# A change to a kernel

A Trainium2 kernel in raw Bass for eight cores. Each change is traced through the code before it is run; then its result is given, and at the end why.

## The inputs

From the reference program:

~~~python
D_MODEL = 1024
BATCH = 16
SEQ = 2048
DEPTH = 1
CONV_WIDTH = D_MODEL
CONV_KERNEL = 31
GLA_HEADS = 4
GLA_KEY_DIM = D_MODEL // 2
GLA_VAL_DIM = D_MODEL
GLA_DK = GLA_KEY_DIM // GLA_HEADS
GLA_DV = GLA_VAL_DIM // GLA_HEADS
GATE_RANK = 16
GATE_TEMP = 16.0
CHUNK = 64
EPS = 1e-6
IN_SIZES = (CONV_WIDTH, CONV_WIDTH, CONV_WIDTH,
            GLA_KEY_DIM, GLA_KEY_DIM, GLA_VAL_DIM, GATE_RANK, GLA_VAL_DIM,
            D_MODEL, D_MODEL)
IN_SPLITS = tuple(int(s) for s in np.cumsum(IN_SIZES)[:-1])
IN_WIDTH = int(sum(IN_SIZES))
kernel_name = "hybrid_conformer_conv_gla_gated_merge"
def setup_inputs(seed: int = 0) -> dict:
    key = jax.random.key(seed)
    ks = jax.random.split(key, 16)
    f32 = jnp.float32
    nrm = lambda k, shape, scale: jax.random.normal(k, shape, f32) * scale
    L = DEPTH
    return {
        "x": jax.random.normal(ks[0], (BATCH, SEQ, D_MODEL), f32),
        "norm_g": 1.0 + nrm(ks[1], (L, D_MODEL), 0.02),
        "w_in": nrm(ks[2], (L, D_MODEL, IN_WIDTH), D_MODEL ** -0.5),
        "conv_w": nrm(ks[3], (L, CONV_KERNEL, CONV_WIDTH), CONV_KERNEL ** -0.5),
        "conv_b": nrm(ks[4], (L, CONV_WIDTH), 0.02),
        "conv_ln_g": 1.0 + nrm(ks[5], (L, CONV_WIDTH), 0.02),
        "conv_ln_b": nrm(ks[6], (L, CONV_WIDTH), 0.02),
        "w_conv_out": nrm(ks[7], (L, CONV_WIDTH, D_MODEL), CONV_WIDTH ** -0.5),
        "gate_w2": nrm(ks[8], (L, GATE_RANK, GLA_KEY_DIM), GATE_RANK ** -0.5),
        "gate_b": nrm(ks[9], (L, GLA_KEY_DIM), 0.1),
        "gla_norm_g": 1.0 + nrm(ks[10], (L, GLA_DV), 0.02),
        "w_gla_out": nrm(ks[11], (L, GLA_VAL_DIM, D_MODEL), GLA_VAL_DIM ** -0.5),
        "w_out": nrm(ks[12], (L, D_MODEL, D_MODEL), D_MODEL ** -0.5),
        "final_g": 1.0 + nrm(ks[13], (D_MODEL,), 0.02),
    }
~~~

## The kernel

This version passes the check below. Parts that the changes do not touch are left out, as marked.

~~~python
import numpy as np
from contextlib import ExitStack
import concourse.bass as bass
import concourse.mybir as mybir
from concourse.bass_utils import run_bass_kernel_spmd
F32 = mybir.dt.float32
BF16 = mybir.dt.bfloat16
AF = mybir.ActivationFunctionType
ALU = mybir.AluOpType
ENGS = ("pe", "act", "dve", "pool", "sp")
D = 1024
SEQ = 2048
NCORE = 8
TOK_CORE = 4096
T = 512
NT = TOK_CORE // T
TPS = SEQ // T
EPS = 1e-6
NR = 18
KTAPS = 31
U_CG = lambda c: 2 * c
U_CV = lambda c: 2 * c + 1
U_V = lambda half: 16 + 4 * half
U_CONV = lambda c: 24 + c
U_Q = lambda h: 32 + h
U_K = lambda h: 36 + h
U_GR = lambda half: 40 + 4 * half
U_CZ = lambda c: 48 + c
U_MC = lambda c: 56 + c
U_WCO = lambda c: 64 if c == 0 else 63 + 3 * c
U_MG = lambda c: 65 if c == 0 else 64 + 3 * c
U_WGO = lambda c: 68 + 3 * c if c < 7 else 87
U_WO = lambda half: 88 + 4 * half
N_U = 96
class Buf:
    __slots__ = ("name", "w", "r")
    def __init__(self, name):
        self.name = name
        self.w = None
        self.r = {}
class Op:
    __slots__ = ("eng", "fn", "waits", "marked", "clock", "idx", "dma_sem", "dma_val")
class Sched:
    def __init__(self):
        self.prog = {e: [] for e in ENGS}
        self.clock = {e: {} for e in ENGS}
        self.dma_cnt = {}
        self._dma_clock = {}
        self.n_waits = 0
    def op(self, eng, fn, reads=(), writes=(), dma_sem=None):
        is_dma = dma_sem is not None
        deps = {}
        def add(tok, raw):
            if tok is None:
                return
            if tok[0] == "e" and tok[1] == eng and not is_dma and not raw and eng == "pe":
                return
            k = (tok[0], tok[1])
            if deps.get(k, -1) < tok[2]:
                deps[k] = tok[2]
        for b in reads:
            add(b.w, True)
        for b in writes:
            add(b.w, False)
            for kk, vv in b.r.items():
                add((kk[0], kk[1], vv), False)
        clk = self.clock[eng]
        o = Op()
        o.eng = eng
        o.fn = fn
        o.waits = []
        o.marked = False
        o.dma_sem = dma_sem
        o.idx = len(self.prog[eng])
        for k, v in deps.items():
            if clk.get(k, -1) >= v:
                continue
            o.waits.append((k, v))
            self.n_waits += 1
            if k[0] == "e":
                src = self.prog[k[1]][v]
                src.marked = True
                src_clock = src.clock
            else:
                src_clock = self._dma_clock[(k[1], v)]
            for kk, vv in src_clock.items():
                if clk.get(kk, -1) < vv:
                    clk[kk] = vv
            if clk.get(k, -1) < v:
                clk[k] = v
        if is_dma:
            val = self.dma_cnt.get(dma_sem, 0) + 16
            self.dma_cnt[dma_sem] = val
            o.dma_val = val
            tok = ("d", dma_sem, val)
            self._dma_clock[(dma_sem, val)] = dict(clk)
        else:
            tok = ("e", eng, o.idx)
        o.clock = dict(clk)
        self.prog[eng].append(o)
        for b in reads:
            b.r[(tok[0], tok[1])] = tok[2]
        for b in writes:
            b.w = tok
            b.r = {}
        return tok
    def finalize_counts(self):
        self.cnts = {}
        for e in ENGS:
            c = 0
            lst = []
            for o in self.prog[e]:
                if o.marked:
                    c += 1
                lst.append(c)
            self.cnts[e] = lst
# ... lines 117 to 130 left out
def build_nc(n_tiles=NT):
    nc = bass.Bass("TRN2", target_bir_lowering=False)
    x_d = nc.dram_tensor("x", [TOK_CORE, D], F32, kind="ExternalInput").ap()
    w_f = nc.dram_tensor("w", [N_U, 128, 1024], F32, kind="ExternalInput").ap()
    pp_d = nc.dram_tensor("pp", [128, 40], F32, kind="ExternalInput").ap()
    gw2_d = nc.dram_tensor("gw2", [128, 512], F32, kind="ExternalInput").ap()
    ng_d = nc.dram_tensor("ng", [D], F32, kind="ExternalInput").ap()
    fg_d = nc.dram_tensor("fg", [D], F32, kind="ExternalInput").ap()
    cst_d = nc.dram_tensor("cst", [128, 512], F32, kind="ExternalInput").ap()
    out_d = nc.dram_tensor("out", [TOK_CORE, D], F32, kind="ExternalOutput").ap()
    w_b = nc.dram_tensor("w_b", [N_U, 128, 1024], BF16, kind="Internal").ap()
    usc_t = nc.dram_tensor("usc", [4, 128, 544], BF16, kind="Internal")
    usc = usc_t.ap()
    S = Sched()
    dma_sem_names = []
    def newsem(name):
        dma_sem_names.append(name)
        return name
    with ExitStack() as es:
        def sb(name, shape, dt):
            return es.enter_context(nc.sbuf_tensor("sb_" + name, shape, dt))
        def ps(name, shape, dt):
            return es.enter_context(nc.psum_tensor("ps_" + name, shape, dt))
# ... lines 154 to 156 left out
        maskb = sb("maskb", [128, 128], BF16)
        onesb = sb("onesb", [128, 128], BF16)
        scanm = sb("scanm", [128, 512], BF16)
        Gn = sb("Gn", [128, D], F32)
        Gf = sb("Gf", [128, D], F32)
        pp = sb("pp", [128, 40], F32)
# ... lines 163 to 176 left out
        halo = sb("halo", [128, 8, 32], BF16)
        U1 = sb("U1", [128, 8, T], F32)
        sgr = sb("sgr", [128, 4, D], BF16)
        vT = sb("vT", [128, 4, D], BF16)
        yb = sb("yb", [128, 8, T], BF16)
        qs = sb("qs", [128, 4, T], BF16)
        ks = sb("ks", [128, 4, T], BF16)
        Tst = sb("Tst", [128, 4, 256], F32)
        Rbf = sb("Rbf", [128, 2, 4, 256], BF16)
        ssx = sb("ssx", [128, 16], F32)
        sso = sb("sso", [128, 4, 4], F32)
        tail = sb("tail", [128, 4], F32)
        gar = sb("gar", [128, 4, 4], F32)
        FP = sb("FP", [128, 10, 512], F32)
        HP = sb("HP", [128, 4, 512], BF16)
        junk = sb("junk", [128, 256], BF16)
        pb = [ps("pb%d" % i, [128, 512], F32) for i in range(6)]
        pb6 = ps("pb6", [128, 1024], BF16)
        pb7 = ps("pb7", [128, 512], F32)
        pb = pb + [pb6, pb7]
        eng_sems = {e: es.enter_context(nc.semaphore("s_" + e)) for e in ENGS}
        B = {}
        def mk(name, n=None):
            if n is None:
                B[name] = Buf(name)
            else:
                B[name] = [Buf("%s%d" % (name, i)) for i in range(n)]
        for nm in ["cst", "identb", "maskb", "onesb", "scanm", "Gn", "Gf", "pp", "gw2", "glr", "wglr",
                   "tail", "gar", "junk"]:
            mk(nm)
        mk("halo", 8); mk("ssx", 16); mk("sso", 4); mk("Tst", 4)
        mk("wn", NR); mk("xa", 2); mk("hb", 2); mk("hT", 2); mk("u", 4)
        mk("U1", 8); mk("aconv", 8); mk("sgr", 4); mk("vT", 4); mk("agla", 4); mk("yb", 8)
        mk("qs", 4); mk("ks", 4); mk("on", 2); mk("kts", 2); mk("atm", 2)
        mk("FP", 10); mk("HP", 4); mk("pb", 8)
        mk("w_b", N_U)
        mk("outdone", 4)
        B["Rbf"] = [[Buf("Rbf%d_%d" % (i, h)) for h in range(4)] for i in range(2)]
        B["u4"] = [[Buf("u4_%d_%d" % (i, g)) for g in range(4)] for i in range(8)]
        mk("usc", 4)
        PB = B["pb"]
        U4ALL = [b for l in B["u4"] for b in l]
        OVER = B["aconv"] + B["agla"] + B["on"] + B["kts"] + B["atm"]
        def handoff(srcs, dsts):
            for d in dsts:
                for s_ in srcs:
                    toks = dict(s_.r)
                    if s_.w is not None:
                        toks[(s_.w[0], s_.w[1])] = max(toks.get((s_.w[0], s_.w[1]), -1), s_.w[2])
                    for kk, vv in toks.items():
                        if d.r.get(kk, -1) < vv:
                            d.r[kk] = vv
# ... lines 229 to 232 left out
        S.op("sp", lambda e: e.dma_start(out=Gf[:], in_=fg_d.partition_broadcast(128)), writes=[B["Gf"]],
             dma_sem=newsem("c_gf"))
        S.op("pool", lambda e: e.dma_start(out=gw2[:], in_=gw2_d), writes=[B["gw2"]], dma_sem=newsem("c_gw"))
        cast_pos = [0]
        def issue_casts(upto, step=4):
            upto = min(upto, N_U)
            while cast_pos[0] < upto:
                a = cast_pos[0]
                b_ = min(a + step, upto)
                S.op("pool", lambda e, a=a, b_=b_: e.dma_start(out=w_b[a:b_], in_=w_f[a:b_]),
                     writes=B["w_b"][a:b_], dma_sem=newsem("cn%d" % a))
                cast_pos[0] = b_
# ... lines 245 to 247 left out
        S.op("dve", lambda e: e.tensor_scalar(out=pp[:, 32:36], in0=pp[:, 32:36], scalar1=-1.0, scalar2=0.0,
                                              op0=ALU.mult, op1=ALU.add), reads=[B["pp"]], writes=[B["pp"]])
        S.op("dve", lambda e: e.memset(scanm[:], 1.0), writes=[B["scanm"]])
        S.op("dve", lambda e: e.memset(scanm[:].rearrange("p (c t) -> p c t", c=4)[:, :, 0:1], 0.0),
             reads=[B["scanm"]], writes=[B["scanm"]])
        S.op("dve", lambda e: e.memset(u[:], 0.0), writes=B["u"])
        S.op("dve", lambda e: e.memset(onesb[:], 1.0), writes=[B["onesb"]])
        nar_sems = [newsem("wn%d" % i) for i in range(NR)]
        loaded = [0]
        n_total = n_tiles * N_U
        def ensure(g):
            lim = min(g, n_total)
            while loaded[0] < lim:
                m = loaded[0]
                slot = m % NR
                uid = m % N_U
                assert B["w_b"][uid].w is not None, ("cast not issued", uid)
                S.op("sp", lambda e, slot=slot, uid=uid: e.dma_start(out=wn[:, slot, :], in_=w_b[uid]),
                     reads=[B["w_b"][uid]], writes=[B["wn"][slot]], dma_sem=nar_sems[slot])
                loaded[0] += 1
        last = [-1]
        def units(t, uid, n):
            g = t * N_U + uid
            assert g == last[0] + 1, (uid, last[0] - t * N_U)
            last[0] = g + n - 1
            ensure(g + NR)
            return [(wn[:, (g + i) % NR, :], B["wn"][(g + i) % NR]) for i in range(n)]
        def unit(t, uid):
            return units(t, uid, 1)[0]
        pj = {"set": [0, 1], "i": 0}
        def set_pbanks(banks):
            pj["set"] = list(banks)
            pj["i"] = 0
        def next_pbank():
            pj["i"] = (pj["i"] + 1) % len(pj["set"])
            return pj["set"][pj["i"]]
        def proj_fm(t, uid, hbuf):
            wap, wbuf = unit(t, uid)
            bi = next_pbank()
            for kc in range(8):
                S.op("pe", lambda e, bi=bi, kc=kc, wap=wap: e.matmul(
                    pb[bi][:], lhsT=wap[:, kc * 128:(kc + 1) * 128], rhs=hT[:, hbuf, kc, :],
                    start=(kc == 0), stop=(kc == 7)),
                    reads=[wbuf, B["hT"][hbuf]], writes=[PB[bi]])
            return bi
        def proj_from(t, uid, src, srcbufs, perk=False):
            wap, wbuf = unit(t, uid)
            bi = next_pbank()
            for kc in range(8):
                S.op("pe", lambda e, bi=bi, kc=kc, wap=wap: e.matmul(
                    pb[bi][:], lhsT=wap[:, kc * 128:(kc + 1) * 128], rhs=src[:, kc, :],
                    start=(kc == 0), stop=(kc == 7)),
                    reads=[wbuf] + ([srcbufs[kc]] if perk else list(srcbufs)), writes=[PB[bi]])
            return bi
        xa_sems = [newsem("xa0"), newsem("xa1")]
        def pre_load(t, s):
            p = s % 2
            r0 = t * T + s * 128
            S.op("sp", lambda e, p=p, r0=r0: e.dma_start(out=xa[:, p, :], in_=x_d[r0:r0 + 128, :]),
                 writes=[B["xa"][p]], dma_sem=xa_sems[p])
        def pre_elem(t, s):
            p = s % 2
            col = (t * 4 + s) % 8
            S.op("act", lambda e, p=p, col=col: e.activation(
                out=hb[:, p, :], in_=xa[:, p, :], func=AF.Square, accum_out=ssx[:, col:col + 1]),
                reads=[B["xa"][p]], writes=[B["hb"][p], B["ssx"][col]])
            S.op("pool", lambda e, col=col: e.tensor_scalar(
                out=ssx[:, col:col + 1], in0=ssx[:, col:col + 1], scalar1=1.0 / D, scalar2=EPS,
                op0=ALU.mult, op1=ALU.add), reads=[B["ssx"][col]], writes=[B["ssx"][col]])
            S.op("pool", lambda e, col=col: e.tensor_tensor(
                out=ssx[:, col:col + 1], in0=ssx[:, col:col + 1], in1=pp[:, 26:27], op=ALU.pow),
                reads=[B["ssx"][col], B["pp"]], writes=[B["ssx"][col]])
            S.op("dve", lambda e, p=p, col=col: e.scalar_tensor_tensor(
                out=hb[:, p, :], in0=xa[:, p, :], scalar=ssx[:, col:col + 1], in1=Gn[:],
                op0=ALU.mult, op1=ALU.mult),
                reads=[B["xa"][p], B["ssx"][col], B["Gn"]], writes=[B["hb"][p]])
        def pre_pe(t, s):
            p = s % 2
            hbuf = t % 2
            for c in range(8):
                S.op("pe", lambda e, p=p, c=c: e.transpose(
                    out=pb6[:, c * 128:(c + 1) * 128], in_=hb[:, p, c * 128:(c + 1) * 128], identity=identb[:]),
                    reads=[B["hb"][p], B["identb"]], writes=[PB[6]])
            S.op("act", lambda e, hbuf=hbuf, s=s: e.activation(
                out=hT[:, hbuf, :, s * 128:(s + 1) * 128],
                in_=pb6[:].rearrange("p (c t) -> p c t", c=8), func=AF.Copy),
                reads=[PB[6]], writes=[B["hT"][hbuf]])
        xr_sems = [newsem("xr%d" % i) for i in range(4)]
        out_sems = [newsem("o%d" % i) for i in range(4)]
        u4_sems = [[newsem("u4s_%d_%d" % (i, g)) for g in range(4)] for i in range(8)]
        usc_sems = [newsem("usc%d" % i) for i in range(4)]
        MU, RS = 8, 9
        def glu(t, c):
            hbuf = t % 2
            ub = c % 4
            th = 8 + c % 2
            bg = proj_fm(t, U_CG(c), hbuf)
            S.op("act", lambda e, bg=bg, th=th: e.activation(out=FP[:, th, :], in_=pb[bg][:], func=AF.Tanh, scale=0.5),
                 reads=[PB[bg]], writes=[B["FP"][th]])
            bv = proj_fm(t, U_CV(c), hbuf)
            S.op("pool", lambda e, ub=ub, c=c: e.tensor_copy(out=u[:, ub, 0:30], in_=halo[:, c, 0:30]),
                 reads=[B["halo"][c]], writes=[B["u"][ub]])
            S.op("dve", lambda e, bv=bv, th=th, ub=ub: e.scalar_tensor_tensor(
                out=u[:, ub, 30:542], in0=FP[:, th, :], scalar=1.0, in1=pb[bv][:], op0=ALU.add, op1=ALU.mult),
                reads=[PB[bv], B["FP"][th]], writes=[B["u"][ub]])
            S.op("pool", lambda e, ub=ub, c=c: e.tensor_copy(out=halo[:, c, 0:30], in_=u[:, ub, 512:542]),
                 reads=[B["u"][ub]], writes=[B["halo"][c]])
            S.op("sp", lambda e, ub=ub: e.dma_start(out=usc[ub], in_=u[:, ub, :]),
                 reads=[B["u"][ub]], writes=[B["usc"][ub]], dma_sem=usc_sems[ub])
        def shift(c):
            ub = c % 4
            for g in range(4):
                src = bass.AP(usc_t, ub * 128 * 544 + g, [[544, 32], [32 * 544, 4], [1, 540]])
                S.op("sp", lambda e, c=c, g=g, src=src: e.dma_start(
                    out=u4[32 * g:32 * g + 32, c, :, 0:540], in_=src),
                    reads=[B["usc"][ub]], writes=[B["u4"][c][g]], dma_sem=u4_sems[c][g])
        def conv_mm(t, c):
            wap, wbuf = unit(t, U_CONV(c))
            cbk = c % 4
            for j in range(8):
                for b in range(4):
                    S.op("pe", lambda e, cbk=cbk, j=j, b=b, c=c, wap=wap: e.matmul(
                        pb[cbk][32 * b:32 * b + 32, :], lhsT=wap[:, b * 256 + j * 32:b * 256 + j * 32 + 32],
                        rhs=u4[:, c, b, 4 * j:4 * j + 512],
                        start=(j == 0), stop=(j == 7), tile_position=(0, 32 * b)),
                        reads=[wbuf] + B["u4"][c], writes=[PB[cbk]])
            S.op("act", lambda e, cbk=cbk, c=c: e.activation(
                out=U1[:, c, :], in_=pb[cbk][:], func=AF.Identity, scale=0.5, bias=pp[:, c:c + 1]),
                reads=[PB[cbk], B["pp"]], writes=[B["U1"][c]])
            vsq = 2 + c % 2
            S.op("act", lambda e, cbk=cbk, c=c, vsq=vsq: e.activation(
                out=HP[:, vsq, :], in_=pb[cbk][:], func=AF.Square, scale=0.5, bias=pp[:, c:c + 1]),
                reads=[PB[cbk], B["pp"]], writes=[B["HP"][vsq]])
            vbi = c % 2
            S.op("dve", lambda e, c=c, vbi=vbi: e.tensor_copy(out=HP[:, vbi, :], in_=U1[:, c, :]),
                 reads=[B["U1"][c]], writes=[B["HP"][vbi]])
        def conv_stat(c):
            for q, hp in ((4, c % 2), (5, 2 + c % 2)):
                for b in range(4):
                    S.op("pe", lambda e, hp=hp, c=c, b=b, q=q: e.matmul(
                        pb[q][32 * b:32 * b + 32, :], lhsT=onesb[:, 32 * b:32 * b + 32], rhs=HP[:, hp, :],
                        start=(c == 0), stop=(c == 7), tile_position=(0, 32 * b)),
                        reads=[B["onesb"], B["HP"][hp]], writes=[PB[q]])
        def conv_rstd():
            S.op("dve", lambda e: e.tensor_scalar(out=FP[:, MU, :], in0=pb[4][:], scalar1=1.0 / D, scalar2=0.0,
                                                  op0=ALU.mult, op1=ALU.add),
                 reads=[PB[4]], writes=[B["FP"][MU]])
            S.op("dve", lambda e: e.tensor_tensor(out=FP[:, RS, :], in0=FP[:, MU, :], in1=FP[:, MU, :], op=ALU.mult),
                 reads=[B["FP"][MU]], writes=[B["FP"][RS]])
            S.op("dve", lambda e: e.scalar_tensor_tensor(out=FP[:, RS, :], in0=pb[5][:], scalar=1.0 / D,
                                                         in1=FP[:, RS, :], op0=ALU.mult, op1=ALU.subtract),
                 reads=[PB[5], B["FP"][RS]], writes=[B["FP"][RS]])
            S.op("act", lambda e: e.activation(out=FP[:, RS, :], in_=FP[:, RS, :], func=AF.Ln, bias=pp[:, 30:31]),
                 reads=[B["FP"][RS], B["pp"]], writes=[B["FP"][RS]])
            S.op("act", lambda e: e.activation(out=FP[:, RS, :], in_=FP[:, RS, :], func=AF.Exp, scale=-0.5),
                 reads=[B["FP"][RS]], writes=[B["FP"][RS]])
        def ln(c):
            S.op("pool", lambda e, c=c: e.tensor_tensor(out=U1[:, c, :], in0=U1[:, c, :], in1=FP[:, MU, :],
                                                        op=ALU.subtract),
                 reads=[B["U1"][c], B["FP"][MU]], writes=[B["U1"][c]])
            S.op("dve", lambda e, c=c: e.tensor_tensor(out=U1[:, c, :], in0=U1[:, c, :], in1=FP[:, RS, :],
                                                       op=ALU.mult),
                 reads=[B["U1"][c], B["FP"][RS]], writes=[B["U1"][c]])
            S.op("act", lambda e, c=c: e.activation(out=U1[:, c, :], in_=U1[:, c, :], func=AF.Silu,
                                                    scale=pp[:, 8 + c:9 + c], bias=pp[:, 16 + c:17 + c]),
                 reads=[B["U1"][c], B["pp"]], writes=[B["U1"][c]])
        def cz(t, c):
            bz = proj_fm(t, U_CZ(c), t % 2)
            S.op("act", lambda e, bz=bz, c=c: e.activation(out=aconv[:, c, :], in_=pb[bz][:], func=AF.Silu),
                 reads=[PB[bz]], writes=[B["aconv"][c]])
            S.op("dve", lambda e, c=c: e.tensor_tensor(out=aconv[:, c, :], in0=U1[:, c, :], in1=aconv[:, c, :],
                                                       op=ALU.mult),
                 reads=[B["U1"][c], B["aconv"][c]], writes=[B["aconv"][c]])
        def mc(t, c):
            bm = proj_fm(t, U_MC(c), t % 2)
            S.op("act", lambda e, bm=bm, c=c: e.activation(out=yb[:, c, :], in_=pb[bm][:], func=AF.Tanh, scale=0.5),
                 reads=[PB[bm]], writes=[B["yb"][c]])
        def gate_in(t):
            hbuf = t % 2
            bi = next_pbank()
            S.op("pe", lambda e: e.drain())
            for kc in range(8):
                q = kc % 4
                S.op("pe", lambda e, bi=bi, kc=kc, q=q: e.matmul(
                    pb[bi][32 * q:32 * q + 32, :], lhsT=wglr[:, kc * 32:kc * 32 + 32], rhs=hT[:, hbuf, kc, :],
                    start=(kc < 4), stop=(kc >= 4), tile_position=(0, 32 * q)),
                    reads=[B["wglr"], B["hT"][hbuf]], writes=[PB[bi]])
            S.op("pe", lambda e: e.drain())
            S.op("act", lambda e, bi=bi: e.activation(out=glr[:], in_=pb[bi][:], func=AF.Copy),
                 reads=[PB[bi]], writes=[B["glr"]])
        def gate_z(t):
            for h in range(4):
                bi = next_pbank()
                S.op("pe", lambda e, bi=bi, h=h: e.matmul(pb[bi][:], lhsT=gw2[:, h * 128:(h + 1) * 128], rhs=glr[:],
                                                          start=True, stop=True),
                     reads=[B["glr"], B["gw2"]], writes=[PB[bi]])
                S.op("act", lambda e, bi=bi, h=h: e.activation(out=FP[:, 4 + h, :], in_=pb[bi][:], func=AF.Exp,
                                                               scale=-1.0, bias=pp[:, 32 + h:33 + h]),
                     reads=[PB[bi], B["pp"]], writes=[B["FP"][4 + h]])
            f4 = FP[:, 4:8, :].rearrange("p a t -> p (a t)")
            S.op("act", lambda e: e.activation(out=f4, in_=f4, func=AF.Ln, bias=1.0),
                 reads=B["FP"][4:8], writes=B["FP"][4:8])
# ... lines 450 to 454 left out
        def decay_scan(h):
            S.op("dve", lambda e: e.tensor_tensor_scan(
                out=FP[:, 4 + h, :], data0=scanm[:], data1=FP[:, 4 + h, :], initial=0.0, op0=ALU.mult, op1=ALU.add),
                reads=[F4[h], B["scanm"]], writes=[F4[h]])
        def decay_sub(h):
            a = slice(4 * h, 4 * h + 4)
            S.op("dve", lambda e: e.tensor_tensor(out=x3[:, a, :], in0=f3[:, a, :],
                                                  in1=f3[:, a, 63:64].to_broadcast([128, 4, 128]),
                                                  op=ALU.subtract), reads=[F4[h]], writes=[X4[h]])
        def decay_exp():
# ... lines 465 to 475 left out
            S.op("act", lambda e: e.activation(out=gar[:], in_=gar[:], func=AF.Exp, scale=-1.0 / 16.0),
                 reads=[B["gar"]], writes=[B["gar"]])
        def wide_tm(t, uid, dst, dstb, func, split):
            hbuf = t % 2
            half = (uid - (U_V(0) if split else U_GR(0))) // 4
            sl = units(t, uid, 4)
            for s in range(4):
                bi = next_pbank()
                for kc in range(8):
                    wap, wbuf = sl[kc // 2]
                    S.op("pe", lambda e, bi=bi, kc=kc, s=s, wap=wap: e.matmul(
                        pb[bi][:], lhsT=hT[:, hbuf, kc, s * 128:(s + 1) * 128],
                        rhs=wap[:, (kc % 2) * 512:(kc % 2) * 512 + 512], start=(kc == 0), stop=(kc == 7)),
                        reads=[wbuf, B["hT"][hbuf]], writes=[PB[bi]])
                if split and (half == 0 or s % 2 == 0):
                    S.op("dve", lambda e, bi=bi, s=s, half=half: e.tensor_copy(
                        out=dst[:, s, half * 512:(half + 1) * 512], in_=pb[bi][:]),
                        reads=[PB[bi]], writes=[dstb[s]])
                else:
                    S.op("act", lambda e, bi=bi, s=s, half=half: e.activation(
                        out=dst[:, s, half * 512:(half + 1) * 512], in_=pb[bi][:], func=func),
                        reads=[PB[bi]], writes=[dstb[s]])
        def qk(t, h):
            bq = proj_fm(t, U_Q(h) if h < 4 else U_K(h - 4), t % 2)
            if h < 4:
                S.op("dve", lambda e, bq=bq, h=h: e.scalar_tensor_tensor(
                    out=qs[:, h, :], in0=pb[bq][:], scalar=float(128 ** -0.5), in1=FP[:, h, :],
                    op0=ALU.mult, op1=ALU.mult), reads=[PB[bq], B["FP"][h]], writes=[B["qs"][h]])
            else:
                S.op("dve", lambda e, bq=bq, h=h: e.tensor_tensor(
                    out=ks[:, h - 4, :], in0=pb[bq][:], in1=FP[:, h, :], op=ALU.mult),
                    reads=[PB[bq], B["FP"][h]], writes=[B["ks"][h - 4]])
        def rbf(t, s):
            p = (t * 4 + s) % 2
            for h in range(4):
                S.op("pool", lambda e, p=p, h=h, s=s: e.tensor_scalar(
                    out=Rbf[:, p, h, :], in0=Tst[:, h, :], scalar1=gar[:, h, s:s + 1], scalar2=1.0,
                    op0=ALU.mult, op1=ALU.mult),
                    reads=[B["Tst"][h], B["gar"]], writes=[B["Rbf"][p][h]])
        def gla_a(t, s):
            cs = slice(s * 128, (s + 1) * 128)
            p = s % 2
            for h in range(4):
                S.op("pe", lambda e, h=h: e.matmul(pb[4][:, h * 128:(h + 1) * 128], lhsT=ks[:, h, cs],
                                                   rhs=qs[:, h, cs], start=True, stop=True),
                     reads=[B["ks"][h], B["qs"][h]], writes=[PB[4]])
            for h in range(4):
                S.op("pe", lambda e, h=h: e.transpose(out=pb6[:, h * 128:(h + 1) * 128], in_=ks[:, h, cs],
                                                      identity=identb[:]),
                     reads=[B["ks"][h], B["identb"]], writes=[PB[6]])
            S.op("dve", lambda e, p=p: e.tensor_tensor(
                out=atm[:, p, :].rearrange("p (h t) -> p h t", h=4), in0=pb[4][:].rearrange("p (h t) -> p h t", h=4),
                in1=maskb[:].unsqueeze(1).to_broadcast([128, 4, 128]), op=ALU.mult),
                reads=[PB[4], B["maskb"]], writes=[B["atm"][p]])
            S.op("act", lambda e, p=p: e.activation(out=kts[:, p, :], in_=pb6[:, 0:512], func=AF.Copy),
                 reads=[PB[6]], writes=[B["kts"][p]])
        def gla_b(t, s):
            cs = slice(s * 128, (s + 1) * 128)
            p = s % 2
            rp = (t * 4 + s) % 2
            for h in range(4):
                ob, oc = h // 2, (h % 2) * 256
                S.op("pe", lambda e, h=h, ob=ob, oc=oc: e.matmul(
                    pb[ob][:, oc:oc + 256], lhsT=atm[:, p, h * 128:(h + 1) * 128],
                    rhs=vT[:, s, h * 256:(h + 1) * 256], start=True, stop=False),
                    reads=[B["vT"][s], B["atm"][p]], writes=[PB[ob]])
                S.op("pe", lambda e, h=h, ob=ob, oc=oc: e.matmul(
                    pb[ob][:, oc:oc + 256], lhsT=qs[:, h, cs], rhs=Rbf[:, rp, h, :], start=False, stop=True),
                    reads=[B["Rbf"][rp][h], B["qs"][h]], writes=[PB[ob]])
            for h in range(4):
                kb, kc0 = 2 + h // 2, (h % 2) * 256
                S.op("pe", lambda e, h=h, kb=kb, kc0=kc0: e.matmul(
                    pb[kb][:, kc0:kc0 + 256], lhsT=kts[:, p, h * 128:(h + 1) * 128],
                    rhs=vT[:, s, h * 256:(h + 1) * 256], start=True, stop=True),
                    reads=[B["kts"][p], B["vT"][s]], writes=[PB[kb]])
            for h in range(4):
                kb, kc0 = 2 + h // 2, (h % 2) * 256
                S.op("dve", lambda e, h=h, kb=kb, kc0=kc0: e.scalar_tensor_tensor(
                    out=Tst[:, h, :], in0=Tst[:, h, :], scalar=gar[:, h, s:s + 1],
                    in1=pb[kb][:, kc0:kc0 + 256], op0=ALU.mult, op1=ALU.add),
                    reads=[B["Tst"][h], B["gar"], PB[kb]], writes=[B["Tst"][h]])
            if s < 3:
                rbf(t, s + 1)
            for h in range(4):
                ob, oc = h // 2, (h % 2) * 256
                S.op("act", lambda e, h=h, ob=ob, oc=oc: e.activation(
                    out=junk[:], in_=pb[ob][:, oc:oc + 256], func=AF.Square, accum_out=sso[:, s, h:h + 1]),
                    reads=[PB[ob]], writes=[B["junk"], B["sso"][s]])
            S.op("pool", lambda e: e.tensor_scalar(
                out=sso[:, s, :], in0=sso[:, s, :], scalar1=1.0 / 256, scalar2=EPS,
                op0=ALU.mult, op1=ALU.add), reads=[B["sso"][s]], writes=[B["sso"][s]])
            S.op("pool", lambda e: e.tensor_tensor(
                out=sso[:, s, :], in0=sso[:, s, :], in1=pp[:, 26:30], op=ALU.pow),
                reads=[B["sso"][s], B["pp"]], writes=[B["sso"][s]])
            for h in range(4):
                ob, oc = h // 2, (h % 2) * 256
                S.op("dve", lambda e, h=h, ob=ob, oc=oc: e.scalar_tensor_tensor(
                    out=on[:, p, h * 256:(h + 1) * 256], in0=pb[ob][:, oc:oc + 256], scalar=sso[:, s, h:h + 1],
                    in1=sgr[:, s, h * 256:(h + 1) * 256], op0=ALU.mult, op1=ALU.mult),
                    reads=[PB[ob], B["sso"][s], B["sgr"][s]], writes=[B["on"][p]])
        def gla_c(t, s):
            cs = slice(s * 128, (s + 1) * 128)
            p = s % 2
            for c in range(8):
                S.op("pe", lambda e, c=c: e.transpose(out=pb6[:, c * 128:(c + 1) * 128],
                                                      in_=on[:, p, c * 128:(c + 1) * 128], identity=identb[:]),
                     reads=[B["on"][p], B["identb"]], writes=[PB[6]])
            ov = pb6[:].rearrange("p (h c t) -> p h c t", h=4, c=2)
            av = agla[:, :, cs].rearrange("p (h c) t -> p h c t", c=2)
            for c2 in range(2):
                S.op("act", lambda e, c2=c2, ov=ov, av=av: e.activation(
                    out=av[:, :, c2, :], in_=ov[:, :, c2, :], func=AF.Copy, scale=pp[:, 24 + c2:25 + c2]),
                    reads=[PB[6], B["pp"]], writes=[B["agla"][s]])
        def u1v(s):
            return U1[:, 2 * s:2 * s + 2, :].rearrange("p a t -> p (a t)")
        def xr_load(t, s):
            r0 = t * T + s * 128
            S.op("sp", lambda e: e.dma_start(out=u1v(s), in_=x_d[r0:r0 + 128, :]),
                 writes=B["U1"][2 * s:2 * s + 2], dma_sem=xr_sems[s])
        def store(t, s):
            r0 = t * T + s * 128
            S.op("sp", lambda e: e.dma_start(out=out_d[r0:r0 + 128, :], in_=u1v(s)),
                 reads=B["U1"][2 * s:2 * s + 2], writes=[B["outdone"][s]], dma_sem=out_sems[s])
        def fin(t, s):
            col = 8 + (t * 4 + s) % 8
            ub = B["U1"][2 * s:2 * s + 2]
            hv = HP[:, 0:2, :].rearrange("p a t -> p (a t)")
            S.op("act", lambda e: e.activation(out=hv, in_=u1v(s), func=AF.Square, accum_out=ssx[:, col:col + 1]),
                 reads=ub, writes=[B["HP"][0], B["HP"][1], B["ssx"][col]])
            S.op("pool", lambda e: e.tensor_scalar(
                out=ssx[:, col:col + 1], in0=ssx[:, col:col + 1], scalar1=1.0 / D, scalar2=EPS,
                op0=ALU.mult, op1=ALU.add), reads=[B["ssx"][col]], writes=[B["ssx"][col]])
            S.op("pool", lambda e: e.tensor_tensor(
                out=ssx[:, col:col + 1], in0=ssx[:, col:col + 1], in1=pp[:, 26:27], op=ALU.pow),
                reads=[B["ssx"][col], B["pp"]], writes=[B["ssx"][col]])
            S.op("dve", lambda e: e.scalar_tensor_tensor(
                out=u1v(s), in0=u1v(s), scalar=ssx[:, col:col + 1], in1=Gf[:], op0=ALU.mult, op1=ALU.mult),
                reads=ub + [B["ssx"][col], B["Gf"]], writes=ub)
        def wout(t, more):
            def mm(bi, sl, s, kc):
                wap, wbuf = sl[kc // 2]
                S.op("pe", lambda e: e.matmul(
                    pb[bi][:], lhsT=yb[:, kc, s * 128:(s + 1) * 128],
                    rhs=wap[:, (kc % 2) * 512:(kc % 2) * 512 + 512], start=(kc == 0), stop=(kc == 7)),
                    reads=[wbuf, B["yb"][kc]], writes=[PB[bi]])
            def add(bi, half, s):
                ub = B["U1"][2 * s + half]
                S.op("dve", lambda e: e.scalar_tensor_tensor(
                    out=U1[:, 2 * s + half, :], in0=pb[bi][:], scalar=0.5, in1=U1[:, 2 * s + half, :],
                    op0=ALU.mult, op1=ALU.add), reads=[PB[bi], ub], writes=[ub])
            if more:
                gate_in(t + 1)
            sl = units(t, U_WO(0), 4)
            b01 = [next_pbank(), next_pbank()]
            for s in range(2):
                for kc in range(7):
                    mm(b01[s], sl, s, kc)
            for s in range(2):
                mm(b01[s], sl, s, 7)
                add(b01[s], 0, s)
            if more:
                gate_z(t + 1)
            for s in (2, 3):
                bi = next_pbank()
                for kc in range(8):
                    mm(bi, sl, s, kc)
                add(bi, 0, s)
            sl = units(t, U_WO(1), 4)
            for s in range(4):
                bi = next_pbank()
                for kc in range(8):
                    mm(bi, sl, s, kc)
                add(bi, 1, s)
                fin(t, s)
        def tile(t):
            hbuf = t % 2
            more = t + 1 < n_tiles
            if t % TPS == 0:
                S.op("pool", lambda e: e.memset(halo[:], 0.0), writes=B["halo"])
                S.op("pool", lambda e: e.memset(Tst[:], 0.0), writes=B["Tst"])
                S.op("pool", lambda e: e.memset(tail[:], 0.0), writes=[B["tail"]])
            handoff(OVER, U4ALL)
            set_pbanks([0, 1, 2, 3, 4, 5, 7])
            for c in range(8):
                if t == 0:
                    issue_casts(2 * c + 2 + NR + 8)
                glu(t, c)
                if c < 4:
                    decay_scan(c)
                else:
                    decay_sub(c - 4)
                if t > 0 and c in (0, 1, 2):
                    store(t - 1, c)
                    if c == 2:
                        store(t - 1, 3)
                if c >= 1:
                    shift(c - 1)
            if t == 0:
                issue_casts(N_U)
            decay_exp()
            shift(7)
            wide_tm(t, U_V(0), vT, B["vT"], AF.Copy, True)
            wide_tm(t, U_V(1), vT, B["vT"], AF.Copy, True)
            S.op("pe", lambda e: e.drain())
            for c in range(9):
                if c < 8:
                    conv_mm(t, c)
                if c >= 1:
                    conv_stat(c - 1)
            S.op("pe", lambda e: e.drain())
            handoff(U4ALL, OVER)
            conv_rstd()
            set_pbanks([0, 1, 2, 3, 7])
            for h in range(8):
                qk(t, h)
                if h < 4:
                    ln(h)
            rbf(t, 0)
            for c in range(4, 8):
                ln(c)
            wide_tm(t, U_GR(0), sgr, B["sgr"], AF.Silu, False)
            wide_tm(t, U_GR(1), sgr, B["sgr"], AF.Silu, False)
            set_pbanks([5, 7])
            nf = [0]
            def filler():
                i = nf[0]
                nf[0] += 1
                if i < 8:
                    cz(t, i)
                else:
                    mc(t, i - 8)
            for s in range(4):
                gla_a(t, s)
                filler()
                if s > 0:
                    gla_c(t, s - 1)
                gla_b(t, s)
                for _ in range(3):
                    filler()
                if more and s == 1:
                    pre_load(t + 1, 0)
                    pre_load(t + 1, 1)
                if s >= 2:
                    xr_load(t, 2 * s - 4)
                    xr_load(t, 2 * s - 3)
            set_pbanks([0, 1, 2, 3, 4, 5, 7])
            def g_wco(c):
                by = proj_from(t, U_WCO(c), aconv, B["aconv"], True)
                t1 = 2 + c % 2
                S.op("dve", lambda e, by=by, t1=t1, c=c: e.scalar_tensor_tensor(
                    out=FP[:, t1, :], in0=yb[:, c, :], scalar=1.0, in1=pb[by][:], op0=ALU.add, op1=ALU.mult),
                    reads=[PB[by], B["yb"][c]], writes=[B["FP"][t1]])
            def g_mg(c):
                bm = proj_fm(t, U_MG(c), hbuf)
                g2 = c % 2
                S.op("act", lambda e, bm=bm, g2=g2: e.activation(out=FP[:, g2, :], in_=pb[bm][:], func=AF.Tanh,
                                                                 scale=0.5),
                     reads=[PB[bm]], writes=[B["FP"][g2]])
            def g_wgo(c):
                by = proj_from(t, U_WGO(c), agla, B["agla"])
                g2, t1 = c % 2, 2 + c % 2
                S.op("dve", lambda e, by=by, g2=g2: e.scalar_tensor_tensor(
                    out=FP[:, g2, :], in0=FP[:, g2, :], scalar=1.0, in1=pb[by][:], op0=ALU.add, op1=ALU.mult),
                    reads=[PB[by], B["FP"][g2]], writes=[B["FP"][g2]])
                S.op("pool", lambda e, c=c, t1=t1, g2=g2: e.tensor_tensor(out=yb[:, c, :], in0=FP[:, t1, :],
                                                                          in1=FP[:, g2, :], op=ALU.add),
                     reads=[B["FP"][t1], B["FP"][g2]], writes=[B["yb"][c]])
            for c in range(8):
                g_wco(c)
                g_mg(c)
                if c == 0:
                    gla_c(t, 3)
                else:
                    g_wgo(c - 1)
                if more:
# ... lines 751 to 760 left out
        issue_casts(8, 2)
        for s_ in range(4):
            pre_elem(0, s_)
            if s_ < 2:
                pre_load(0, s_ + 2)
            pre_pe(0, s_)
        issue_casts(NR + 4)
        set_pbanks([0, 1, 2, 3, 4, 5, 7])
        gate_in(0)
        gate_z(0)
        for t in range(n_tiles):
            tile(t)
        for s_ in range(4):
            store(n_tiles - 1, s_)
        S.op("sp", None, reads=B["outdone"], writes=B["outdone"])
        S.finalize_counts()
        dma_sems = {n: es.enter_context(nc.semaphore(n)) for n in dma_sem_names}
        with nc.Block() as block:
            @block.tensor
            def _(e):
                S.replay("pe", e, eng_sems, dma_sems)
            @block.scalar
            def _(e):
                S.replay("act", e, eng_sems, dma_sems)
            @block.vector
            def _(e):
                S.replay("dve", e, eng_sems, dma_sems)
            @block.gpsimd
            def _(e):
                S.replay("pool", e, eng_sems, dma_sems)
            @block.sync
            def _(e):
                S.replay("sp", e, eng_sems, dma_sems)
    return nc, S
def _unit(W, col0, ncols, width):
    blk = np.zeros((1024, width), np.float32)
    blk[:, :ncols] = W[:, col0:col0 + ncols]
    return blk.reshape(8, 128, width).transpose(1, 0, 2).reshape(128, 8 * width)
# ... lines 799 to 824 left out
def _const_tables():
    j = np.arange(128)[:, None]
    i = np.arange(128)[None, :]
    ident = (j == i).astype(np.float32)
    le = (j <= i).astype(np.float32)
    return np.concatenate([ident, le], axis=1).astype(np.float32)
# ... lines 831 to 835 left out
    pp = np.zeros((128, 40), np.float32)
# ... lines 837 to 852 left out
def kernel(x, norm_g, w_in, conv_w, conv_b, conv_ln_g, conv_ln_b, w_conv_out,
           gate_w2, gate_b, gla_norm_g, w_gla_out, w_out, final_g):
    in_maps = _prep_inputs(x, norm_g, w_in, conv_w, conv_b, conv_ln_g, conv_ln_b, w_conv_out,
                           gate_w2, gate_b, gla_norm_g, w_gla_out, w_out, final_g)
    nc, _ = build_nc()
    res = run_bass_kernel_spmd(nc, in_maps, core_ids=list(range(NCORE)))
    out = np.stack([np.asarray(r["out"], dtype=np.float32) for r in res.results], axis=0)
    return out.reshape(16, SEQ, D)
~~~

## The check

Each version is built for the chip and then run in the instruction-level simulator with its race detector on. The run must end, and the outputs must be finite and agree with the reference within bounds. A version can fail by a data race, a semaphore race, a deadlock, NaN or inf, wrong values, a read of memory that it has not written, or a refusal by the build. The simulator fills memory that was never written with NaN and refuses most reads of bytes that still belong to an earlier tile. The race detector takes semaphore waits and drains, with what follows from them, as order. Queue order serves between TensorE's matmuls and transposes, except in the row-tile case below; on another engine it does not order a compute instruction's write after an earlier compute instruction's read, whatever the distance. It also counts as data races, when nothing orders them, two engines on one PSUM bank and 32-partition quadrant, reads included; two matmuls from different row tiles of one tiling mode into one bank and quadrant; and two Pool instructions in which different Q7 cores both read or both write the same 16 partitions, the cores being counted from each operand's start partition. A wait on an engine's compute instruction covers its earlier compute instructions. Most reads of SBUF or PSUM bytes last written under another tensor's name are refused, padding included.

## Change 1, to the kernel above

~~~diff
--- before.py
+++ after.py
@@ -190,6 +190,7 @@
         FP = sb("FP", [128, 10, 512], F32)
         HP = sb("HP", [128, 4, 512], BF16)
         junk = sb("junk", [128, 256], BF16)
+        sqb = sb("sqb", [128, 2, 512], F32)
         pb = [ps("pb%d" % i, [128, 512], F32) for i in range(6)]
         pb6 = ps("pb6", [128, 1024], BF16)
         pb7 = ps("pb7", [128, 512], F32)
@@ -208,7 +209,7 @@
         mk("wn", NR); mk("xa", 2); mk("hb", 2); mk("hT", 2); mk("u", 4)
         mk("U1", 8); mk("aconv", 8); mk("sgr", 4); mk("vT", 4); mk("agla", 4); mk("yb", 8)
         mk("qs", 4); mk("ks", 4); mk("on", 2); mk("kts", 2); mk("atm", 2)
-        mk("FP", 10); mk("HP", 4); mk("pb", 8)
+        mk("FP", 10); mk("sqb", 2); mk("HP", 4); mk("pb", 8)
         mk("w_b", N_U)
         mk("outdone", 4)
         B["Rbf"] = [[Buf("Rbf%d_%d" % (i, h)) for h in range(4)] for i in range(2)]
@@ -277,7 +278,7 @@
         pj = {"set": [0, 1], "i": 0}
         def set_pbanks(banks):
             pj["set"] = list(banks)
-            pj["i"] = 0
+            pj["i"] = -1
         def next_pbank():
             pj["i"] = (pj["i"] + 1) % len(pj["set"])
             return pj["set"][pj["i"]]
@@ -337,6 +338,8 @@
         u4_sems = [[newsem("u4s_%d_%d" % (i, g)) for g in range(4)] for i in range(8)]
         usc_sems = [newsem("usc%d" % i) for i in range(4)]
         MU, RS = 8, 9
+        S1, S2 = 8, 9
+        CBK = [0, 1, 2, 3, 5, 7]
         def glu(t, c):
             hbuf = t % 2
             ub = c % 4
@@ -363,7 +366,7 @@
                     reads=[B["usc"][ub]], writes=[B["u4"][c][g]], dma_sem=u4_sems[c][g])
         def conv_mm(t, c):
             wap, wbuf = unit(t, U_CONV(c))
-            cbk = c % 4
+            cbk = CBK[c % 6]
             for j in range(8):
                 for b in range(4):
                     S.op("pe", lambda e, cbk=cbk, j=j, b=b, c=c, wap=wap: e.matmul(
@@ -371,23 +374,30 @@
                         rhs=u4[:, c, b, 4 * j:4 * j + 512],
                         start=(j == 0), stop=(j == 7), tile_position=(0, 32 * b)),
                         reads=[wbuf] + B["u4"][c], writes=[PB[cbk]])
-            S.op("act", lambda e, cbk=cbk, c=c: e.activation(
-                out=U1[:, c, :], in_=pb[cbk][:], func=AF.Identity, scale=0.5, bias=pp[:, c:c + 1]),
+            sq, sqbuf = (FP[:, S2, :], B["FP"][S2]) if c == 0 else (sqb[:, c % 2, :], B["sqb"][c % 2])
+            S.op("dve", lambda e: e.tensor_scalar(
+                out=U1[:, c, :], in0=pb[cbk][:], scalar1=0.5, scalar2=pp[:, c:c + 1], op0=ALU.mult, op1=ALU.add),
                 reads=[PB[cbk], B["pp"]], writes=[B["U1"][c]])
-            vsq = 2 + c % 2
-            S.op("act", lambda e, cbk=cbk, c=c, vsq=vsq: e.activation(
-                out=HP[:, vsq, :], in_=pb[cbk][:], func=AF.Square, scale=0.5, bias=pp[:, c:c + 1]),
-                reads=[PB[cbk], B["pp"]], writes=[B["HP"][vsq]])
-            vbi = c % 2
-            S.op("dve", lambda e, c=c, vbi=vbi: e.tensor_copy(out=HP[:, vbi, :], in_=U1[:, c, :]),
-                 reads=[B["U1"][c]], writes=[B["HP"][vbi]])
-        def conv_stat(c):
-            for q, hp in ((4, c % 2), (5, 2 + c % 2)):
-                for b in range(4):
-                    S.op("pe", lambda e, hp=hp, c=c, b=b, q=q: e.matmul(
-                        pb[q][32 * b:32 * b + 32, :], lhsT=onesb[:, 32 * b:32 * b + 32], rhs=HP[:, hp, :],
-                        start=(c == 0), stop=(c == 7), tile_position=(0, 32 * b)),
-                        reads=[B["onesb"], B["HP"][hp]], writes=[PB[q]])
+            S.op("act", lambda e: e.activation(out=sq, in_=U1[:, c, :], func=AF.Square),
+                 reads=[B["U1"][c]], writes=[sqbuf])
+            if c >= 1:
+                a, abuf = (U1[:, 0, :], B["U1"][0]) if c == 1 else (FP[:, S1, :], B["FP"][S1])
+                S.op("dve", lambda e: e.tensor_tensor(out=FP[:, S1, :], in0=a, in1=U1[:, c, :], op=ALU.add),
+                     reads=[abuf, B["U1"][c]], writes=[B["FP"][S1]])
+                S.op("pool", lambda e: e.tensor_tensor(out=FP[:, S2, :], in0=FP[:, S2, :], in1=sq, op=ALU.add),
+                     reads=[B["FP"][S2], sqbuf], writes=[B["FP"][S2]])
+        def conv_stat():
+            for i, sl in ((0, S1), (1, S2)):
+                S.op("dve", lambda e, i=i, sl=sl: e.tensor_copy(out=HP[:, 2 * i, :], in_=FP[:, sl, :]),
+                     reads=[B["FP"][sl]], writes=[B["HP"][2 * i]])
+                S.op("dve", lambda e, i=i, sl=sl: e.tensor_tensor(out=HP[:, 2 * i + 1, :], in0=FP[:, sl, :],
+                                                                  in1=HP[:, 2 * i, :], op=ALU.subtract),
+                     reads=[B["FP"][sl], B["HP"][2 * i]], writes=[B["HP"][2 * i + 1]])
+            for i in range(2):
+                for k in range(2):
+                    S.op("pe", lambda e, i=i, k=k: e.matmul(pb[4 + i][:], lhsT=onesb[:], rhs=HP[:, 2 * i + k, :],
+                                                            start=(k == 0), stop=(k == 1)),
+                         reads=[B["onesb"], B["HP"][2 * i + k]], writes=[PB[4 + i]])
         def conv_rstd():
             S.op("dve", lambda e: e.tensor_scalar(out=FP[:, MU, :], in0=pb[4][:], scalar1=1.0 / D, scalar2=0.0,
                                                   op0=ALU.mult, op1=ALU.add),
@@ -567,6 +577,8 @@
             S.op("pool", lambda e: e.tensor_tensor(
                 out=sso[:, s, :], in0=sso[:, s, :], in1=pp[:, 26:30], op=ALU.pow),
                 reads=[B["sso"][s], B["pp"]], writes=[B["sso"][s]])
+        def gla_on(t, s):
+            p = s % 2
             for h in range(4):
                 ob, oc = h // 2, (h % 2) * 256
                 S.op("dve", lambda e, h=h, ob=ob, oc=oc: e.scalar_tensor_tensor(
@@ -608,6 +620,9 @@
             S.op("pool", lambda e: e.tensor_tensor(
                 out=ssx[:, col:col + 1], in0=ssx[:, col:col + 1], in1=pp[:, 26:27], op=ALU.pow),
                 reads=[B["ssx"][col], B["pp"]], writes=[B["ssx"][col]])
+        def fin_b(t, s):
+            col = 8 + (t * 4 + s) % 8
+            ub = B["U1"][2 * s:2 * s + 2]
             S.op("dve", lambda e: e.scalar_tensor_tensor(
                 out=u1v(s), in0=u1v(s), scalar=ssx[:, col:col + 1], in1=Gf[:], op0=ALU.mult, op1=ALU.mult),
                 reads=ub + [B["ssx"][col], B["Gf"]], writes=ub)
@@ -647,6 +662,8 @@
                     mm(bi, sl, s, kc)
                 add(bi, 1, s)
                 fin(t, s)
+                if s >= 2:
+                    fin_b(t, s - 2)
         def tile(t):
             hbuf = t % 2
             more = t + 1 < n_tiles
@@ -660,14 +677,14 @@
                 if t == 0:
                     issue_casts(2 * c + 2 + NR + 8)
                 glu(t, c)
+                if t > 0 and c < 2:
+                    fin_b(t - 1, 2 + c)
                 if c < 4:
                     decay_scan(c)
                 else:
                     decay_sub(c - 4)
-                if t > 0 and c in (0, 1, 2):
+                if t > 0 and c < 4:
                     store(t - 1, c)
-                    if c == 2:
-                        store(t - 1, 3)
                 if c >= 1:
                     shift(c - 1)
             if t == 0:
@@ -677,21 +694,21 @@
             wide_tm(t, U_V(0), vT, B["vT"], AF.Copy, True)
             wide_tm(t, U_V(1), vT, B["vT"], AF.Copy, True)
             S.op("pe", lambda e: e.drain())
-            for c in range(9):
-                if c < 8:
-                    conv_mm(t, c)
-                if c >= 1:
-                    conv_stat(c - 1)
+            for c in range(8):
+                conv_mm(t, c)
             S.op("pe", lambda e: e.drain())
             handoff(U4ALL, OVER)
-            conv_rstd()
-            set_pbanks([0, 1, 2, 3, 7])
+            set_pbanks([2, 3, 7, 0, 1])
             for h in range(8):
                 qk(t, h)
-                if h < 4:
-                    ln(h)
+                if h == 1:
+                    conv_stat()
+                if h == 2:
+                    conv_rstd()
+                if h >= 3:
+                    ln(h - 3)
             rbf(t, 0)
-            for c in range(4, 8):
+            for c in range(5, 8):
                 ln(c)
             wide_tm(t, U_GR(0), sgr, B["sgr"], AF.Silu, False)
             wide_tm(t, U_GR(1), sgr, B["sgr"], AF.Silu, False)
@@ -704,13 +721,18 @@
                     cz(t, i)
                 else:
                     mc(t, i - 8)
+            gla_a(t, 0)
+            filler()
             for s in range(4):
-                gla_a(t, s)
+                gla_b(t, s)
                 filler()
-                if s > 0:
-                    gla_c(t, s - 1)
-                gla_b(t, s)
-                for _ in range(3):
+                if s < 3:
+                    gla_a(t, s + 1)
+                gla_on(t, s)
+                filler()
+                filler()
+                if s < 3:
+                    gla_c(t, s)
                     filler()
                 if more and s == 1:
                     pre_load(t + 1, 0)
@@ -718,7 +740,7 @@
                 if s >= 2:
                     xr_load(t, 2 * s - 4)
                     xr_load(t, 2 * s - 3)
-            set_pbanks([0, 1, 2, 3, 4, 5, 7])
+            set_pbanks([5, 7, 4, 2, 3, 0, 1])
             def g_wco(c):
                 by = proj_from(t, U_WCO(c), aconv, B["aconv"], True)
                 t1 = 2 + c % 2
@@ -771,6 +793,8 @@
         for t in range(n_tiles):
             tile(t)
         for s_ in range(4):
+            if s_ >= 2:
+                fin_b(n_tiles - 1, s_)
             store(n_tiles - 1, s_)
         S.op("sp", None, reads=B["outdone"], writes=B["outdone"])
         S.finalize_counts()
~~~

### Trace

1. Hunks in order.
- New SBUF tensor `sqb` [128,2,512] F32, 4096 bytes per partition, with Bufs `sqb0`, `sqb1`.
- `set_pbanks` starts at -1, so the first bank handed out is entry 0 of the set.
- `S1, S2 = 8, 9` are the same FP slots as `MU, RS` and as `th` in `glu`; `CBK = [0,1,2,3,5,7]`.
- `conv_mm`: bank `CBK[c % 6]`, DVE evacuation into `U1`, ACT Square into `FP[9]` or `sqb`, DVE sum in `FP[8]`, Pool sum in `FP[9]`.
- `conv_stat`: bf16 high and low parts in `HP[0..3]`, two matmuls each into `pb[4]` and `pb[5]`.
- `gla_on` is split from `gla_b`; `fin_b` is split from `fin`.
- `wout` calls `fin_b(t, s-2)` for s = 2, 3; `tile` calls `fin_b(t-1, 2+c)` for c < 2 and `store(t-1, c)` for c < 4.
- Statistics move inside the `qk` loop, where `ln` now starts at h==3, banks [2,3,7,0,1].
- The GLA loop is reordered; the final bank set is [5,7,4,2,3,0,1].
- The tail adds `fin_b(n_tiles-1, 2)` and `(…, 3)`.

2. How order arises. `S.op` adds a wait on the last writer for each read, and on the last writer and all readers for each write. Only PE write-after-PE dependencies are skipped. Two reads of one Buf are not ordered. Each dependency points to an earlier issued op, so the waits form no cycle. The open questions are program-order dataflow, undeclared accesses, and two engines reading one PSUM bank. `replay`, `decay_exp`, the definitions of `x3`, `u4`, `aconv` and the end of `tile` are left out.

3. Space. Growth is 4096 bytes per partition. The shapes at lines 154-156 and 163-176 are left out, so the total cannot be formed.

4. `conv_mm` dataflow.
- c=0, bank 0: DVE writes `U1[0]` and ACT squares it into `FP[9]`.
- c=1, bank 1: the square goes to `sqb[1]`, DVE sets `FP[8] = U1[0] + U1[1]`, Pool sets `FP[9] += sqb[1]`.
- c=2, bank 2: `sqb[0]`, then `FP[8] += U1[2]`.
- c=4, 5 use banks 5 and 7; c=6, 7 use banks 0 and 1 with `sqb[0]`, `sqb[1]`.

Is `sqb` read before it is written? ACT's `writes=[sqbuf]` precedes Pool's `reads=[..., sqbuf]` in the same call, over all 512 columns. The rewrite at c+2 waits on Pool's read. The lambdas have no default arguments, but `c`, `cbk`, `sq` and `a` are locals of each call, bound once, so a late replay sees the right values. The earlier `th` readers of `FP[8]` and `FP[9]` (DVE in `glu`) sit in those Bufs' `r` and are waited on. PSUM now has a single reader here, DVE. Pool touches SBUF only, with every operand starting at partition 0. The DVE op takes one PSUM tensor, an immediate and an SBUF pointer scalar. The Trainium skill's page "PSUM — Partial Sum Buffer" allows one PSUM tensor input and does not count pointer scalars.

5. `conv_stat` against `conv_rstd`: do the aliased slots clash? At h==1 DVE copies `FP[8]` to `HP[0]`, forms `HP[1] = FP[8] - HP[0]`, and does likewise from `FP[9]` into `HP[2]`, `HP[3]`. At h==2 `conv_rstd` writes `FP[MU]` from `pb[4]`, after the matmuls that read `HP`, which follow those copies. It writes `FP[RS]` with a write-after-read wait on the DVE subtract. The all-ones `lhsT` sums 128 partitions of a sum over 8 chunks, which is 1024 channels and agrees with `1.0 / D`. High plus low carries more precision than one bf16 copy.

6. Banks 4 and 5. The `qk` set [2,3,7,0,1] gives h=0..7 the banks 2,3,7,0,1,2,3,7, never 4 or 5. `pb[5]` was read by DVE at c=4, and `writes=[PB[4 + i]]` waits for that read. Each group begins with `start=(k == 0)` over 128 partitions of its own bank, in banks 4 and 5 separately. The matmuls are full-array and come after the second `drain`. `ln(0..4)` at h=3..7 and `ln(5..7)` afterwards cover all eight chunks, all after `conv_rstd`. `qk` reads `FP[0..7]` only.

7. GLA loop counts. Fillers number 1 + 4+4+4 + 3 = 16, giving 8 `cz` and 8 `mc` in rising unit order, which meets the `units` assert. After s=0 five fillers have run, and after s=1 nine, so `cz(7)` has read `U1[7]` before `xr_load(t,0)`, `(t,1)` at s=2 and `xr_load(t,2)`, `(t,3)` at s=3 overwrite `U1`.

8. GLA parity.
- `gla_a(s+1)` writes `atm` and `kts` at parity (s+1)%2, after `gla_b(s)`, which reads parity s%2.
- On `pb6`, the transposes of `gla_c(s)` wait on ACT's `kts` copy, and those of the next `gla_a` wait on ACT's `agla` copies, all through `PB[6]`.
- `gla_on(s)` reads `pb[0]`, `pb[1]` before `gla_b(s+1)` rewrites them. Fillers use banks 5 and 7, and `gla_a` uses banks 4 and 6, so the outputs survive.
- `gla_c(0..2)` run in the loop, and `gla_c(3)` at c==0 of the last loop, after `gla_on(3)` and before `g_wgo(0)`.

9. Can ACT and DVE read `pb[ob]` together? The same PSUM page counts a read against a read in one bank and quadrant as a collision. `gla_on` reads `B["sso"][s]`, last written by the Pool `pow`. That op follows the Pool scale, which follows the fourth ACT Square, and a wait on that Square covers the earlier three. DVE therefore starts after all four ACT reads. Banks 2 and 3 are read only by the DVE `Tst` update.

10. Final bank set. `g_wco(0)` takes bank 5, `g_mg(0)` bank 7, `g_wco(1)` bank 4, `g_mg(1)` bank 2, `g_wgo(0)` bank 3, and then banks 0 and 1, whose writes wait on the DVE reads of `gla_on(3)`. Each projection's reader is issued inside the same function, so no bank is reissued before it is evacuated. In `wout`, `b01` holds two distinct banks.

11. `fin_b` and `store`. `col = 8 + (4t+s) % 8` gives columns 8..11 for t=0 and 12..15 for t=1. In `wout`, `fin_b(t,0)` and `fin_b(t,1)` follow their `fin`. In the next tile, c=0 issues `fin_b(t-1,2)` then `store(0)`; c=1 issues `fin_b(t-1,3)` then `store(1)`; c=2 and c=3 issue `store(2)` and `store(3)`. Every store follows its scaling. `pre_elem` uses columns 0..7 only. The tail repeats this for t=7. The DVE writes of `U1` in `conv_mm` wait on the store tokens.

12. Does `decay_sub` write into `U1` before a later store? `x3` is left out; `qk` reads `FP[h]` for h<4 as a decay factor. The first `decay_sub` is at c=4 and `store(t-1,3)` is at c=3, so every store is issued before it.

13. Weighing. No printed line shows a race, a cycle, an unwritten read or wrong arithmetic. The riskiest new access is `conv_rstd` overwriting `FP[8]` and `FP[9]`, which hold the sums. It is closed by `reads=[B["FP"][sl], ...]` in `conv_stat`, issued one step earlier. The remaining exposure is the 4 KiB of `sqb` against an SBUF total that cannot be formed from the printed lines. The forecast is a pass.

Verdict before the run: it passes the check (chance of passing: 77 in 100).

### Result

The version passed the check. It also gave the right result on a Trainium2 chip.

## Why change 1 passed

A near version failed with a data race:

~~~text
PsumBankConflict: PSUM bank conflict (core 0): DVE READ(ps_pb0) and the earlier Activation READ(ps_pb0) both use PSUM bank 0, partitions 0-31, and nothing orders them: the earlier instruction is Activation instruction #28 and engine DVE is only synchronized with Activation instructions through #26.
Prior Instruction I-10971 : ACT Activation out=[dt.float32@sb_FP_set+4608:[[5120, 128], [1, 512]]] in=[dt.float32@ps_pb0_set:[[512, 128], [1, 512]], dt.float32@sb_pp_set:[[40, 128], [1, 1]], 0.5, 0] func=ActivationFunctionType.Square  update:S[s_act]++1
[cut]
~~~

From that version to this one:

~~~diff
--- before.py
+++ after.py
@@ -376,10 +376,9 @@
                         reads=[wbuf] + B["u4"][c], writes=[PB[cbk]])
             sq, sqbuf = (FP[:, S2, :], B["FP"][S2]) if c == 0 else (sqb[:, c % 2, :], B["sqb"][c % 2])
-            S.op("act", lambda e: e.activation(
-                out=sq, in_=pb[cbk][:], func=AF.Square, scale=0.5, bias=pp[:, c:c + 1]),
-                reads=[PB[cbk], B["pp"]], writes=[sqbuf])
             S.op("dve", lambda e: e.tensor_scalar(
                 out=U1[:, c, :], in0=pb[cbk][:], scalar1=0.5, scalar2=pp[:, c:c + 1], op0=ALU.mult, op1=ALU.add),
                 reads=[PB[cbk], B["pp"]], writes=[B["U1"][c]])
+            S.op("act", lambda e: e.activation(out=sq, in_=U1[:, c, :], func=AF.Square),
+                 reads=[B["U1"][c]], writes=[sqbuf])
             if c >= 1:
                 a, abuf = (U1[:, 0, :], B["U1"][0]) if c == 1 else (FP[:, S1, :], B["FP"][S1])
~~~

The weakest point is the evacuation of `pb[cbk]` in `conv_mm`. In the code, `S.op` orders a read only after the last writer (`add(b.w, True)`), so two readers of one `PB` entry get no wait between them from that entry.

The message counts a DVE read and an Activation read of one bank and quadrant as a conflict. The Trainium skill's page "PSUM — Partial Sum Buffer" agrees: reads against reads raise a collision error.

The message names the Square of c = 0. Its output `sb_FP_set+4608` is 9 × 512 elements, slot `S2`, and `ps_pb0` is `CBK[0]`. The DVE side is cut; it is likely the `tensor_scalar` with `in0=pb[cbk][:]`. In the near version both listed `PB[cbk]` under `reads`, so each waited on the matmuls and neither on the other.

The passing version leaves DVE as the only reader of that bank in `conv_mm`. The Square takes `in_=U1[:, c, :]` with `reads=[B["U1"][c]]`, which is SBUF and waits on the DVE write. Before the change the bank also had two readers there, but both were on ACT, and DVE copied from `U1`.

The near version on a chip: not run.

The trace in hindsight. Step 4 decided it with "PSUM now has a single reader here, DVE", resting on step 2's "Two reads of one Buf are not ordered". Step 9 closed the same hazard for `gla_on` through `B["sso"][s]`. Step 13 ranked the `FP[8]`/`FP[9]` aliasing as riskiest, whereas the near version broke on the bank read.

Steps 2, 3 and 12 rested on left-out lines (`replay`, the SBUF shapes, `x3`), and step 10's bank sequence assumed that the unprinted end of `tile` takes no bank. The result settles that the 4096 bytes of `sqb` fit and that those lines cause no fault.

To carry over. When a change moves a PSUM evacuation to another engine under a scheduler that orders reads only after writers, list every engine that reads that bank. Check that one engine remains, or that a dependency chain orders the readers.
